# A change to a kernel

A Trainium2 kernel in Tile. Each change is traced through the code before it is run; then its result is given, and at the end why.

## The inputs

From the reference program:

~~~python
D_MODEL = 1024
BATCH = 1
SEQ = 256
DEPTH = 1
SB_WIDTH = D_MODEL // 2
SB_HEAD_DIM = 64
SB_HEADS = SB_WIDTH // SB_HEAD_DIM
SB_BLOCK = 128
HGRN_WIDTH = D_MODEL // 2
HGRN_HEAD_DIM = 128
HGRN_HEADS = HGRN_WIDTH // HGRN_HEAD_DIM
HGRN_CHUNK = 64
N_EXPERTS = 32
TOP_K = 4
D_FF = D_MODEL
SWIGLU_ALPHA = 1.702
SWIGLU_LIMIT = 7.0
EXPERT_BLOCK = 128
DEEPNORM_ALPHA = (2 * DEPTH) ** 0.25
DEEPNORM_BETA = (8 * DEPTH) ** -0.25
LN_EPS = 1e-5
RMS_EPS = 1e-6
IN_SPLITS = (SB_WIDTH, SB_WIDTH, SB_WIDTH, HGRN_WIDTH, HGRN_WIDTH, HGRN_WIDTH, HGRN_WIDTH, D_MODEL, D_MODEL)
IN_WIDTH = sum(IN_SPLITS)
GRID_W = 64
HEAD_DIM = 64
NA_HEADS = D_MODEL // 256
NA_WIDTH = NA_HEADS * HEAD_DIM
NA_KR_MAX = 8
NA_KC = 16
MLA_HEADS = D_MODEL // 128
MLA_NOPE = 64
MLA_ROPE = 32
MLA_V = 64
MLA_Q_RANK = 384
MLA_KV_RANK = 256
MLA_WIDTH = MLA_HEADS * MLA_V
ROPE_THETA = 10000.0
Q_BLOCK = 128
CONV_WIDTH = D_MODEL // 4
CONV_K = 3
D_MIX = NA_WIDTH + MLA_WIDTH + CONV_WIDTH
EPS = 1e-6
def setup_inputs(seed=0):
    out = dict(first_inputs(seed))
    for name, value in second_inputs(seed + 1).items():
        if name != "x":
            out[name + "_2"] = value
    return out
def setup_inputs(seed=0):
    import zlib
    import numpy as np
    out = dict(_drawn_inputs(seed))
    spreads = {}
    factors = {'hgrn_lb_logits': 8.0,
     'hgrn_norm_g': 6.514,
     'router_b': 6.779,
     'expert_b_up': 8.0,
     'expert_b_down': 8.0,
     'norm1_g_2': 3.602,
     'norm2_g_2': 3.8,
     'na_q_g_2': 8.0,
     'na_k_g_2': 8.0,
     'na_rpb_2': 8.0,
     'mla_q_a_g_2': 8.0,
     'mla_kv_a_g_2': 4.115,
     'mla_qn_g_2': 8.0,
     'mla_kn_g_2': 8.0,
     'mla_qr_g_2': 8.0,
     'mla_kr_g_2': 8.0,
     'conv_b_2': 64.0,
     'out_norm_g_2': 3.978}
    for name, (base, spread) in spreads.items():
        noise = np.random.default_rng([zlib.crc32(name.encode()), seed]).standard_normal(out[name].shape)
        drawn = base * np.exp(spread * noise) if base else spread * noise
        out[name] = __import__('jax').numpy.asarray(drawn.astype(out[name].dtype))
    for name, factor in factors.items():
        out[name] = (out[name] * factor).astype(out[name].dtype)
    return out
~~~

## The kernel

This version passes the check below. Parts that the changes do not touch are left out, as marked.

~~~python
import math
from contextlib import ExitStack, contextmanager
import numpy as np
import concourse.bass as bass
import concourse.tile as tile
from concourse import mybir
from concourse._compat import with_exitstack
F32 = mybir.dt.float32
F32R = mybir.dt.float32r
I32 = mybir.dt.int32
AF = mybir.ActivationFunctionType
OP = mybir.AluOpType
PSUM = bass.MemoryType.PSUM
P = 128
T = 256
D = 1024
# ... lines 17 to 21 left out
NE = 32
CAP = 64
def _const_blocks():
# ... lines 25 to 27 left out
    b["ident"] = (s == t)
# ... lines 29 to 32 left out
    for l in range(NL):
        same = (s >> l) == (t >> l)
        levels.append(same & np.where((t >> l) & 1, s <= t, s > t))
        smask.append(((t >> l) == (s >> l) + 1) & (((s >> l) & 1) == 0))
# ... lines 37 to 49 left out
    for k, v in b.items():
        v = np.asarray(v, np.float32)
        out.append(v)
        at[k] = (off, v.shape[1])
        off += v.shape[1]
    return np.ascontiguousarray(np.concatenate(out, 1)), at
# ... lines 56 to 62 stand in the diff
    _o += _w
NCOL = _o
def pack_cols(I):
    def c(a):
        return np.ascontiguousarray(np.asarray(a).reshape(-1, P).T)
    def rows(*parts):
        v = np.concatenate([np.asarray(p).reshape(-1) for p in parts])
        return np.concatenate([v, np.zeros(P - v.size, v.dtype)]).reshape(P, 1)
    nq, nk = np.asarray(I["na_q_g_2"])[0], np.asarray(I["na_k_g_2"])[0]
# ... lines 72 to 78 stand in the diff
def spread_rpb(rpb):
    i = np.arange(64)
    dc = np.clip(i[None, :] - i[:, None] + 15, 0, 30)
    return np.ascontiguousarray(np.asarray(rpb)[0][:, 4:11][:, :, dc].transpose(2, 0, 1, 3))
class Env:
    pass
def rsqrt(nc, dst, ms, eps, t, scale=1.0):
    nc.vector.tensor_scalar(t, ms, scale, eps, op0=OP.mult, op1=OP.add)
    nc.scalar.activation(dst, t, AF.Ln)
    nc.scalar.activation(dst, dst, AF.Exp, scale=-0.5)
    nc.vector.tensor_tensor(t, t, dst, op=OP.mult)
    nc.vector.scalar_tensor_tensor(t, t, -0.5, dst, op0=OP.mult, op1=OP.mult)
    nc.vector.scalar_tensor_tensor(dst, t, 1.5, dst, op0=OP.add, op1=OP.mult)
def split(nc, pool, src, tag, hi_eng="act", lo_eng="dve"):
    hi = pool.tile(list(src.shape), F32R, name=tag + "h")
    lo = pool.tile(list(src.shape), F32R, name=tag + "l")
    split_into(nc, hi, lo, src, hi_eng, lo_eng)
    return hi, lo
def split_into(nc, hi, lo, src, hi_eng="act", lo_eng="dve"):
    if hi_eng == "act":
        nc.scalar.activation(hi, src, AF.Copy)
    elif hi_eng == "dve":
        nc.vector.tensor_copy(hi, src)
    else:
        nc.gpsimd.tensor_copy(hi, src)
    e = nc.vector if lo_eng == "dve" else nc.gpsimd
    e.tensor_tensor(lo, src, hi, op=OP.subtract)
# ... lines 106 to 110 left out
def after(tc, *insts):
    with ExitStack() as ctx:
        for i in insts:
            ctx.enter_context(tc.issue_after(i.ins))
        yield
def setup(ctx, tc, A):
    nc = tc.nc
    E = Env()
    E.nc, E.tc = nc, tc
    E.w2, E.turn = None, 0
    E.w = ctx.enter_context(tc.tile_pool(name="w", bufs=NW))
    E.c = ctx.enter_context(tc.tile_pool(name="c", bufs=1))
    nc.scalar.preload_act_table_set("natural_log_exp_and_others")
    E.ident = E.c.tile([P, P], F32, name="ident")
    nc.sync.dma_start(E.ident, A["consts"][:, 0:P])
    E.cols = E.c.tile([P, NCOL], F32, name="cols")
    nc.sync.dma_start(E.cols, A["cols"])
    return E
def colv(E, name, i=0, n=1, r=slice(None)):
    o = COL[name][0] + i
    return E.cols[r, o:o + n]
def unit(E, src):
# ... lines 133 to 139 left out
    u = pool.tile(list(src.shape), F32, name=name)
    nc.sync.dma_start(u, src)
    return u
class Weights:
    def __init__(self, E, pool, srcs):
        self.E, self.pool, self.srcs, self.at, self.done, self.units = E, pool, srcs, 0, [], []
# ... lines 146 to 158 stand in the diff
        assert str(src) == str(self.srcs[i])
        self.at += 1
        self.ahead(i + 2)
        return self.done[i]
def row_bcast(E, pool, src, n, name, **kw):
    t = pool.tile([P, n], F32, name=name, **kw)
    E.nc.sync.dma_start(t, bass.AP(tensor=src.tensor, offset=src.offset, ap=[[0, P], [1, n]]))
    return t
class LayerNorm:
    def __init__(self, E, tm):
        self.E, self.tm = E, tm
        self.st = tm.tile([P, 2, 4, 6], F32, name="lnst", bufs=1)
    def chunk(self, h, i):
        for a in range(2):
            self.E.nc.vector.bn_stats(self.st[:, a, i], h[:, a, i * 256:(i + 1) * 256])
    def scales(self):
        nc, tm = self.E.nc, self.tm
        mv = tm.tile([P, 2, 2], F32, name="lnmv", bufs=1)
        rs = tm.tile([P, 2, 2], F32, name="lnrs", bufs=1)
        for a in range(2):
            nc.vector.bn_aggr(mv[:, a], self.st[:, a].rearrange("p a b -> p (a b)"))
        rsqrt(nc, rs[:, 0], mv[:, :, 1], 1e-5, rs[:, 1])
        self.mu, self.rs, self.nrs = mv[:, :, 0], rs[:, 0], rs[:, 1]
        nc.vector.tensor_scalar(self.nrs, self.rs, -1.0, None, op0=OP.mult)
    def normal(self, h, a, c):
        self.E.nc.vector.tensor_scalar(h[:, a, c], h[:, a, c], self.mu[:, a:a + 1], self.rs[:, a:a + 1],
                                       op0=OP.subtract, op1=OP.mult)
def phase_a(E, A, open_h1, experts):
    nc, tc = E.nc, E.tc
    with ExitStack() as ctx:
        al = ctx.enter_context(tc.tile_pool(name="al", bufs=1))
        sp2 = ctx.enter_context(tc.tile_pool(name="asp", bufs=4))
        tm = ctx.enter_context(tc.tile_pool(name="atm", bufs=2))
        pp = ctx.enter_context(tc.tile_pool(name="aps", bufs=2, space=PSUM))
# ... lines 193 to 202 left out
        wsplit = Weights(E, sp2, order)
        xsrc = A["x"][0].rearrange("(a p) d -> p a d", p=P)
        w0src = order[0].rearrange("(k p) c -> p k c", p=P)
        x = E.w.tile([P, 2, D], F32, name="u")
# ... lines 207 to 213 left out
        def turn_x(c):
            ps = pp.tile([P, 2, T], F32, name="one")
            for j in range(2):
                for a in range(2):
                    nc.tensor.transpose(ps[:, j, a * P:(a + 1) * P], x[:, a, (c + j) * P:(c + j + 1) * P], E.ident)
            split_into(nc, xTh[:, c:c + 2], xTl[:, c:c + 2], ps)
# ... lines 220 to 223 left out
        pf0 = pp.tile([P, 2, T], F32, name="pj")
        w0s = None
        for i in range(4):
            turn_x(2 * i)
            if i == 0:
                w0s = wsplit.split(w0, 8, 2)
                wsplit.units.append(w0)
                wsplit.done.append(w0s)
                wsplit.at = 1
# ... lines 233 to 235 left out
        wsplit.ahead(2)
        for k in (6, 7):
            mm_n(pf0, w0s, k)
        def proj_t(col):
            w = wsplit(win[:, col:col + 256])
            ps = pp.tile([P, 2, T], F32, name="pj")
# ... lines 242 to 245 left out
        def proj_n(col):
            w = wsplit(win[:, col:col + 256])
            ps = pp.tile([P, 2, T], F32, name="pj")
# ... lines 249 to 251 left out
        def sigm(e, ps):
            nc.scalar.activation(e, ps, AF.Exp, scale=-1.0)
# ... lines 254 to 267 left out
        ps = pp.tile([P, 4, P], F32, name="one")
# ... lines 269 to 475 left out
        def mod_step(n=1):
            for _ in range(n):
                M.step_sum(al2, pp, "one")
# ... lines 479 to 486 left out
            pss = [pp.tile([P, 2, T], F32, name="pj") for _ in range(2)]
# ... lines 488 to 499 left out
        for i in range(2):
# ... lines 501 to 506 left out
            if i == 0:
                x = unit(E, xsrc)
                ln = LayerNorm(E, tm)
# ... lines 510 to 515 left out
        X = experts()
# ... lines 517 to 538 left out
            ps = pp.tile([P, 2, T], F32, name="pj")
# ... lines 540 to 554 left out
        ps = pp.tile([P, 2, NE], F32, name="pj")
# ... lines 556 to 562 left out
def transpose_rows(E, pp, src, dst, tag, copy):
    nc = E.nc
    for c in range(0, 8, 2):
        ps = pp.tile([P, 2, T], F32, name=tag)
        for j in range(2):
            for a in range(2):
                nc.tensor.transpose(ps[:, j, a * P:(a + 1) * P], src[:, a, (c + j) * P:(c + j + 1) * P], E.ident)
        copy(dst, c, ps)
# ... lines 571 to 573 left out
        self.E, self.A, self.wup, self.wdn = E, A, A["expert_w_up"][0], A["expert_w_down"][0]
# ... lines 575 to 599 left out
        nc, E = self.E.nc, self.E
        nc.vector.tensor_tensor(self.grw, self.rw, colv(E, "l1g", 0, 8)[:, :, None].to_broadcast([P, 8, NE]),
                                op=OP.mult)
        ps = pp.tile([P, 2, NE], F32, name=tag)
# ... lines 604 to 606 left out
            nc.tensor.matmul(ps[:, 1], colv(E, "l1b", k).to_broadcast([P, P]), self.rw[:, k], start=False,
                             stop=(k == 7))
# ... lines 609 to 647 left out
    ps = pp.tile([P, 3, NE], F32, name="t")
# ... lines 649 to 671 left out
def phase_b(E, A, X, acc):
    nc, tc = E.nc, E.tc
    up_u, dn_u, bup, it = X.up_u, X.dn_u, X.bup, X.it
    with ExitStack() as ctx:
        b1 = ctx.enter_context(tc.tile_pool(name="b1", bufs=1))
        pp = ctx.enter_context(tc.tile_pool(name="bps", bufs=1, space=PSUM))
# ... lines 678 to 684 left out
        rp = octx.enter_context(tc.tile_pool(name="brt", bufs=1))
# ... lines 686 to 690 left out
        def scale_acc():
            lng = row_bcast(E, rp, A["ln1_g"], D, "lng")
            lnb = row_bcast(E, rp, A["ln1_b"], D, "lnb")
            for t in (lng, lnb):
                nc.scalar.activation(t, t, AF.Copy, scale=ALPHA)
            for a in range(2):
                e = nc.vector if a == 0 else nc.gpsimd
                e.tensor_tensor(acc[:, a], acc[:, a], lng, op=OP.mult)
                e.tensor_tensor(acc[:, a], acc[:, a], lnb, op=OP.add)
        def late():
            with after(tc, *sw_last, last_dg[0]):
# ... lines 702 to 704 left out
        def b_down():
            gT = b1.tile([NE, T], F32, name="gT")
            ps = pp.tile([P, 2, P], F32, name="t")
            for a in range(2):
                nc.tensor.transpose(ps[:NE, a], gates[:, a], E.ident)
            nc.scalar.activation(gT, ps[:NE], AF.Copy)
# ... lines 711 to 718 left out
        def prep_x(g):
# ... lines 720 to 730 left out
            for c in range(0, 8, 2):
# ... lines 732 to 740 left out
                for j in range(2):
                    g_, b_ = colv(E, "l1g", c + j), colv(E, "l1b", c + j)
                    if j == 0:
                        nc.scalar.activation(xg[:, c + j], ps[:, j], AF.Identity, bias=b_, scale=g_)
# ... lines 745 to 748 left out
        def prep_g(g):
            dg = Dm[g]
            for e in range(2):
                ps = pp.tile([P, 2, T], F32, name="t")
                for ee in range(2):
                    for a in range(2):
                        nc.tensor.transpose(ps[:, ee, a * P:(a + 1) * P],
                                            dg[:, a, 2 * e + ee].rearrange("p i s -> p (i s)"), E.ident)
                G = tm.tile([P, 2, T], F32, name="G", bufs=4)
                nc.scalar.activation(G, ps, AF.Copy)
                Gs[4 * g + 2 * e], Gs[4 * g + 2 * e + 1] = G[:, 0], G[:, 1]
        acts = {}
        def up(e):
# ... lines 762 to 764 left out
            sel_e = E.ident[0:NE, e:e + 1].to_broadcast([NE, CAP])
# ... lines 766 to 776 left out
        def dn(e):
            act = acts.pop(e)
            ps = pp.tile([P, 4, P], F32, name="t")
            for b in range(2):
                for j in range(2):
                    nc.tensor.transpose(ps[:, 2 * b + j], act[:, b, j * P:(j + 1) * P], E.ident)
            aT = tm.tile([P, 4, P], F32, name="aT")
            nc.scalar.activation(aT, ps, AF.Copy)
            y = pp.tile([P, 512], F32, name="y")
            for c in range(8):
                b, i, j = c // 4, (c // 2) % 2, c % 2
                for oh in range(2):
                    nc.tensor.matmul(y[oh * 64:(oh + 1) * 64], aT[:, 2 * b + j, i * 64:(i + 1) * 64],
                                     dn_u[e][c // 2][:, c % 2, oh * 512:(oh + 1) * 512], start=(c == 0), stop=(c == 7))
            ys = tm.tile([P, 512], F32, name="ys")
            nc.scalar.activation(ys, y, AF.Copy)
# ... lines 793 to 799 stand in the diff
        prep_x(0)
        ps = up(0)
        scale_acc()
        overflow(E, A, X, rp, pp, R, acc)
        octx.close()
        loaded = load_late(E, A, b1)
        tm = ctx.enter_context(tc.tile_pool(name="btm", bufs=2))
# ... lines 807 to 809 left out
        for e in range(1, NE + 1):
            if e == 2:
                late()
            if e < NE:
# ... lines 814 to 821 left out
def swiglu(nc, tm, ps, shape, n=""):
    g = tm.tile(shape, F32, name="swg" + n, bufs=1)
    s = tm.tile(shape, F32, name="sws" + n, bufs=1)
    l = tm.tile(shape, F32, name="swl" + n, bufs=1)
    act = tm.tile(shape, F32, name="act" + n)
    sl = (slice(None),) * (len(shape) - 1)
    nc.vector.tensor_scalar(g, ps[sl + (slice(0, None, 2),)], 7.0, None, op0=OP.min)
    sg = nc.scalar.activation(s, g, AF.Sigmoid, scale=1.702)
# ... lines 830 to 833 left out
def overflow(E, A, X, b1, pp, R, acc):
    nc, tc = E.nc, E.tc
    wup, wdn, bup = A["expert_w_up"][0], A["expert_w_down"][0], A["expert_b_up"][0]
    it = b1.tile([P, NE], F32, name="ite")
    nc.gpsimd.iota(it, pattern=[[1, NE]], base=0, channel_multiplier=0, allow_small_or_imprecise_dtypes=True)
# ... lines 839 to 842 left out
    with ExitStack() as ctx:
        tm = ctx.enter_context(tc.tile_pool(name="otm", bufs=1))
        with tc.If(nc.values_load(R.flag[0:1, 0:1], min_val=0, max_val=1) > 0):
            idr = tm.tile([P, P], F32R, name="idr")
            nc.scalar.activation(idr, E.ident, AF.Copy)
            hT = tm.tile([P, 8, T], F32, name="hT")
            for k in range(8):
# ... lines 850 to 854 left out
                nc.scalar.activation(hT[:, k], ps[:, 0], AF.Identity, bias=colv(E, "l1b", k), scale=colv(E, "l1g", k))
            with tc.For_i(0, NE, 1) as e:
                nc.vector.tensor_scalar(at, at, 1.0, None, op0=OP.add)
                for a in range(2):
                    w8 = tm.tile([P, NE], F32, name="w8")
# ... lines 860 to 864 left out
                    for b in range(2):
# ... lines 866 to 869 left out
                        for k in range(8):
                            u = tm.tile([P, D], F32, name="ou")
                            nc.sync.dma_start(u, wup[bass.ds(e, 1), k * P:(k + 1) * P, b * D:(b + 1) * D]
# ... lines 873 to 878 left out
                        for j in range(4):
                            nc.tensor.transpose(ps[:, j], act[:, j // 2, (j % 2) * P:(j % 2 + 1) * P], E.ident)
                        nc.scalar.activation(aT[:, 4 * b:4 * b + 4], ps, AF.Copy)
                    ys = [pp.tile([P, 512], F32, name=n) for n in ("y", "c")]
                    for c in range(8):
                        u = tm.tile([P, D], F32, name="ou")
# ... lines 885 to 890 left out
def load_late(E, A, tmp):
    nc = E.nc
    o, w = CAT["grp"]
    E.grp = E.late.tile([P, w], F32, name="kgrp")
# ... lines 895 to 905 left out
    E.bias = E.late.tile([P, 2, 4, T], F32, name="nabias")
# ... lines 907 to 912 left out
def prep_c(E, tmp, loaded):
# ... lines 914 to 921 left out
    E.cs = E.late.tile([P, 2, 2, 16], F32, name="cossin")
    magic = 1.5 * 2.0 ** 23
    c1 = 6.28125
    c2 = np.float32(2 * math.pi - c1)
    c2 = float((c2.view(np.uint32) & np.uint32(0xFFFFF000)).view(np.float32))
# ... lines 927 to 938 left out
    E.ropeC = E.late.tile([P, 2, 2, 32], F32, name="ropeC")
    E.ropeS = E.late.tile([P, 2, 2, 32], F32, name="ropeS")
# ... lines 941 to 946 left out
def prep_sin(E):
    nc = E.nc
    last = nc.scalar.activation(E.cs, E.cs, AF.Sin)
# ... lines 950 to 955 left out
def prep_mod(E, A):
    nc = E.nc
    E.mod = E.c.tile([P, 48], F32, name="mod")
    E.cact = E.c.tile([P, 8], F32, name="cact")
    e = E.c.tile([P, 8], F32, name="cacte")
    cv = colv(E, "c", 0, 8)
    nc.scalar.activation(e, cv, AF.Exp, scale=-1.0)
    nc.vector.tensor_scalar(e, e, 2.0 ** 62, None, op0=OP.min)
    nc.scalar.activation(e, e, AF.Ln, bias=1.0)
    nc.scalar.activation(e, e, AF.Exp, scale=-1.0)
    nc.vector.tensor_mul(E.cact, cv, e)
    E.one = E.c.tile([P, 1], F32, name="one1")
    nc.vector.memset(E.one, 1.0)
def prep_bias(E, loaded):
    ok = loaded[3]
    for a in range(2):
        b = E.bias[:, a].rearrange("p h (j w) -> p (h j) w", j=4)
        for i, op in ((0, OP.mult), (1, OP.add)):
            E.nc.gpsimd.tensor_tensor(b, b, ok[:, None, i * 64:(i + 1) * 64].to_broadcast([P, 16, 64]), op=op)
class Modulation:
    def __init__(self, E, A, thirds, rows):
        self.E, self.w, self.rows = E, A["w_ada_2"][0], rows
        self.todo = [(j, k) for j in thirds for k in range(8)]
    def load(self):
        if not self.todo:
            return None
        self.j, self.k = j, k = self.todo.pop(0)
        return unit(self.E, self.w[k * P:(k + 1) * P, j * 2048:(j + 1) * 2048])
    def step_sum(self, pool, pp, tag):
        nc, E = self.E.nc, self.E
        u = self.load()
# ... lines 987 to 989 left out
        if k == 0:
            self.acc = pool.tile([P, 2048], F32, name="moda")
            nc.scalar.activation(self.acc, u, AF.Copy, scale=E.cact[:, 0:1])
        else:
            nc.scalar.activation(u, u, AF.Copy, scale=E.cact[:, k:k + 1])
# ... lines 995 to 1001 left out
    def step_mm(self, pm, pp, tag):
        nc, E = self.E.nc, self.E
        u = self.load()
# ... lines 1005 to 1007 left out
        if k == 0:
            self.ps = pm.tile([P, 512], F32, name="modp")
# ... lines 1010 to 1014 left out
    def turn(self, src, pp, tag):
        nc, E, j = self.E.nc, self.E, self.j
        row = self.rows("modr")
        nc.gpsimd.memset(row, 0.0)
        for i in range(4):
            nc.scalar.activation(row[32 * i:32 * i + 1], src[32 * i:32 * i + 1], AF.Copy)
        ps = pp.tile([P, 4, P], F32, name=tag)
        for b in range(4):
            nc.tensor.transpose(ps[:, b], row[:, b * P:(b + 1) * P], E.ident)
        v = lambda t: t.rearrange("p (i b) -> p i b", b=4)
        nc.vector.tensor_tensor(v(E.mod[:, j * 16:(j + 1) * 16]), ps[:, :, 0:128:32].rearrange("p b i -> p i b"),
                                v(colv(E, "bada", j * 16, 16)), op=OP.add)
def phase_c(E, A, x1, out, tap):
    nc, tc = E.nc, E.tc
    with ExitStack() as ctx:
        c1 = ctx.enter_context(tc.tile_pool(name="c1", bufs=1))
        sp2 = ctx.enter_context(tc.tile_pool(name="csp", bufs=4))
        x1T = c1.tile([P, 8, T], F32, name="x1T")
        hTh = c1.tile([P, 8, T], F32R, name="hTh")
        hTl = c1.tile([P, 8, T], F32R, name="hTl")
# ... lines 1035 to 1044 left out
        wsplit = Weights(E, sp2, order)
        ab = c1.tile([P, 2, 8], F32, name="ab")
        def scale_ab(i):
            nc.vector.scalar_tensor_tensor(ab[:, i], E.mod[:, 8 + 24 * i:16 + 24 * i], 1.0,
                                           colv(E, "n1g" if i == 0 else "n2g", 0, 8), op0=OP.add, op1=OP.mult)
        scale_ab(0)
        mod = E.mod
        with ExitStack() as ctx2:
            c2 = ctx2.enter_context(tc.tile_pool(name="c2", bufs=1))
            tm = ctx2.enter_context(tc.tile_pool(name="ctm", bufs=2))
            pp = ctx2.enter_context(tc.tile_pool(name="cps", bufs=1, space=PSUM))
            pj_ctx = ctx2.enter_context(ExitStack())
            pj = pj_ctx.enter_context(tc.tile_pool(name="cpj", bufs=3, space=PSUM))
            pm_ = pj_ctx.enter_context(tc.tile_pool(name="cpm", bufs=1, space=PSUM))
            M = Modulation(E, A, (1, 2), lambda n: tm.tile([P, 512], F32, name=n, tag="gsq", bufs=3))
# ... lines 1060 to 1094 stand in the diff
                for k in range(8):
                    for a in range(2):
                        ts = slice(a * P, (a + 1) * P)
                        mm3(nc, ps[:, a], (hTh[:, k, ts], hTl[:, k, ts]), w(k, slice(0, 256)), k + a == 0, k + a == 8)
                return ps
            def proj_t(col):
                w = wsplit(win[:, col:col + 256])
                ps = pj.tile([P, 2, T], F32, name="pj")
                for k in range(8):
                    for j in range(2):
                        mm3(nc, ps[:, j], w(k, slice(j * P, (j + 1) * P)), (hTh[:, k], hTl[:, k]),
                            k + j == 0, k + j == 8)
                return ps
            def head_t(src, dst, width, heads, g, n):
                for h in range(0, heads, 2):
                    ps = pj.tile([P, 2, T], F32, name="pj")
                    for j in range(2):
                        for a in range(2):
                            nc.tensor.transpose(ps[:width, j, a * P:(a + 1) * P],
                                                src[:, a, (h + j) * width:(h + j + 1) * width], E.ident)
                    nc.scalar.activation(dst[:n, h:h + 2], ps[:n], AF.Copy, scale=g)
            def bc(r, n):
                return r[:, :, :, None].to_broadcast([P, 2, r.shape[2], n])
            gq = c2.tile([P, 1], F32, name="gq")
            nc.vector.tensor_scalar(gq, colv(E, "naq"), 0.125, None, op0=OP.mult)
            qn = c2.tile([P, 2, T], F32, name="qn")
            kn = c2.tile([P, 2, T], F32, name="kn")
            vna = c2.tile([P, 2, T], F32, name="vna")
            raw = c2.tile([P, 2, 768], F32, name="raw")
            ch = c2.tile([P, 5, T], F32R, name="ch", tag="mh")
            cl = c2.tile([P, 5, T], F32R, name="cl", tag="ml")
            vm = c2.tile([P, 2, 512], F32, name="vm", tag="lng")
            kc = c2.tile([P, 2, 8, 96], F32, name="kc")
            qc = c2.tile([P, 2, 8, 96], F32, name="qc")
            k3 = c2.tile([96, 8, T], F32, name="k3")
            q3 = c2.tile([96, 8, T], F32, name="q3")
            X = mybir.AxisListType.X
            def qk_norm(col):
                ps = proj_n(col)
                sq = tm.tile([P, 2, T], F32, name="gsq", bufs=3)
                nc.scalar.activation(sq, ps, AF.Square)
                st = tm.tile([P, 3, 2, 4], F32, name="st4")
                nc.vector.tensor_reduce(st[:, 0], sq.rearrange("p a (h d) -> p a h d", d=64), op=OP.add, axis=X)
                rsqrt(nc, st[:, 1], st[:, 0], 1e-6, st[:, 2], 1.0 / 64)
                nc.vector.tensor_tensor(sq.rearrange("p a (h d) -> p a h d", d=64),
                                        ps.rearrange("p a (h d) -> p a h d", d=64), bc(st[:, 1], 64), op=OP.mult)
                return sq
            def c_raw(i):
                nc.scalar.activation(raw[:, :, i * 256:(i + 1) * 256], proj_n(768 + i * 256), AF.Copy)
            def rope(dst, x, heads, i):
# ... lines 1145 to 1150 left out
                nc.vector.tensor_tensor(dst, x, y, op=OP.add)
            def c_norm():
                ss = tm.tile([P, 3, 2, 3], F32, name="css", bufs=1)
                parts = ((0, 384), (384, 640), (640, 672))
                for i, (c0, c1_) in enumerate(parts):
                    for a in range(2):
                        sq = tm.tile([P, 2, T], F32, name="gsq", bufs=3)
                        n = c1_ - c0
                        nc.scalar.activation(sq.rearrange("p a b -> p (a b)")[:, :n], raw[:, a, c0:c1_], AF.Square,
                                             scale=n ** -0.5, accum_out=ss[:, 0, a, i:i + 1])
                rsqrt(nc, ss[:, 1], ss[:, 0], 1e-6, ss[:, 2])
                for i, (c0, c1_) in enumerate(parts):
# ... lines 1163 to 1168 left out
            def c_t(js):
                for j in js:
                    ps = pj.tile([P, 2, T], F32, name="pj")
                    for a in range(2):
                        nc.tensor.transpose(ps[:, 0, a * P:(a + 1) * P], raw[:, a, j * P:(j + 1) * P], E.ident)
                    g = colv(E, "qag", j) if j < 3 else colv(E, "kvag", j - 3)
                    nc.scalar.activation(ch[:, j], ps[:, 0], AF.Copy, scale=g)
                    nc.vector.scalar_tensor_tensor(cl[:, j], ps[:, 0], g, ch[:, j], op0=OP.mult, op1=OP.subtract)
            def ukv(w, a):
                ts = slice(a * P, (a + 1) * P)
                for i in range(2):
                    ps = pj.tile([P, 4, P], F32, name="pj")
# ... lines 1181 to 1183 left out
                    nc.scalar.activation(vm[:, a, i * 256:(i + 1) * 256].rearrange("p (h d) -> p h d", d=64),
                                         ps[:, :, 64:], AF.Copy)
                    sq = tm.tile([P, 4, 64], F32, name="gsq", bufs=3)
                    nc.scalar.activation(sq, ps[:, :, :64], AF.Square)
                    st = tm.tile([P, 3, 4], F32, name="st5")
                    nc.vector.tensor_reduce(st[:, 0], sq, op=OP.add, axis=X)
# ... lines 1190 to 1193 left out
            def uq(hh):
                w = wsplit(wuq[:, hh * 384:(hh + 1) * 384])
                h4 = slice(4 * hh, 4 * hh + 4)
                for a in range(2):
                    ts = slice(a * P, (a + 1) * P)
                    pq = pj.tile([P, 512], F32, name="pj")
# ... lines 1200 to 1204 left out
                    st = tm.tile([P, 3, 2, 4], F32, name="st4")
# ... lines 1206 to 1216 left out
            def mix_norm(c, src):
# ... lines 1218 to 1220 left out
                def rest():
                    pm = pp.tile([P, 512], F32, name="t")
                    nc.tensor.matmul(pm[:, :T], E.grp, sq, start=True, stop=True)
                    rs = tm.tile([P, T], F32, name="mrs", bufs=1)
                    rsqrt(nc, rs, pm[:, :T], 1e-6, sq)
                    nc.vector.scalar_tensor_tensor(m, src, colv(E, "ong", c), rs, op0=OP.mult, op1=OP.mult)
                    split_into(nc, mh[:, c], ml[:, c], m)
                return rest
            cx = c2.tile([P, 2, T], F32, name="cx", tag="raw")
            cb = c2.tile([P, 2, T], F32, name="cb")
            cu = c2.tile([P, 2, T + 2], F32, name="cu", tag="lnb")
            def conv_a():
                nc.scalar.activation(cx, proj_t(1440), AF.Copy)
            def conv_b():
                nc.scalar.activation(cb, proj_t(1696), AF.Copy)
            def conv_c():
# ... lines 1237 to 1239 left out
                for j in range(2):
                    m = mix[:, 6 + j]
                    cw = lambda i: colv(E, "convw", 2 * i + j)
                    nc.vector.tensor_scalar(m, cu[:, j, 0:T], cw(0), colv(E, "convb", j), op0=OP.mult, op1=OP.add)
                    nc.vector.scalar_tensor_tensor(m, cu[:, j, 1:T + 1], cw(1), m, op0=OP.mult, op1=OP.add)
                    nc.vector.scalar_tensor_tensor(m, cu[:, j, 2:T + 2], cw(2), m, op0=OP.mult, op1=OP.add)
                    nc.vector.tensor_mul(m, m, cb[:, j])
                    rests.append(mix_norm(6 + j, m))
# ... lines 1248 to 1253 left out
            mod_step(2)
            c_t((3, 4, 0))
            nk = qk_norm(256)
            mod_step(2)
            c_t((1, 2))
            head_t(nq, qn, P, 2, gq, P)
            wkv = wsplit(wkv_)
            ukv(wkv, 0)
            mod_step()
            head_t(nk, kn, P, 2, colv(E, "nak"), P)
            ukv(wkv, 1)
            mod_step()
            uq(0)
            nc.scalar.activation(vna, proj_n(512), AF.Copy)
            mod_step()
            uq(1)
            mod_step()
            head_t(kc.rearrange("p a h d -> p a (h d)"), k3, 96, 8, colv(E, "kcat", r=slice(0, 96)), 96)
            rope(qc[:, :, :, 64:96], qr, 8, 0)
            PR, PV = {}, {}
            def score(i):
                ps = pp.tile([P, 2, T], F32, name="s", bufs=2)
                if i < 4:
                    hp, r = i // 2, slice((i % 2) * 64, (i % 2) * 64 + 64)
                    for a in range(2):
                        nc.tensor.matmul(ps[:, a], qn[r, hp, a * P:(a + 1) * P], kn[r, hp], start=(a == 0), stop=(a == 1))
                    s = tm.tile([P, 2, T], F32, name="sb", tag="gsq", bufs=3)
                    nc.vector.tensor_tensor(s, ps, E.bias[:, :, i], op=OP.add)
                    scale = 1.0
                else:
                    h = i - 4
                    for a in range(2):
                        nc.tensor.matmul(ps[:, a], q3[:, h, a * P:(a + 1) * P], k3[:, h], start=(a == 0), stop=(a == 1))
                    s, scale = ps, 96.0 ** -0.5
                pr = tm.tile([P, 2, T], F32, name="pr")
                st = tm.tile([P, 2, 2], F32, name="ast")
                nc.vector.tensor_reduce(st[:, 0], s, op=OP.max, axis=X, negate=True)
                if scale != 1.0:
                    nc.vector.tensor_scalar(st[:, 0], st[:, 0], scale, None, op0=OP.mult)
                for a in range(2):
                    nc.scalar.activation(pr[:, a], s[:, a], AF.Exp, bias=st[:, 0, a:a + 1], scale=scale,
                                         accum_out=st[:, 1, a:a + 1])
                nc.vector.reciprocal(st[:, 1], st[:, 1])
                for a in range(2):
                    nc.vector.tensor_scalar(pr[:, a], pr[:, a], st[:, 1, a:a + 1], None, op0=OP.mult)
                PR[i] = pr
            def turn(i):
                pt = pp.tile([P, 2, T], F32, name="t")
                for b in range(2):
                    for a in range(2):
                        nc.tensor.transpose(pt[:, b, a * P:(a + 1) * P], PR[i][:, a, b * P:(b + 1) * P], E.ident)
                pT = tm.tile([P, 2, T], F32, name="pT")
                nc.scalar.activation(pT, pt, AF.Copy)
                PV[i] = pT
            def weigh(i):
                if i % 2 == 0:
                    PV["o"] = pp.tile([P, 512], F32, name="o")
                po = PV["o"][(i % 2) * 64:(i % 2) * 64 + 64, :T]
                v, h = (vna, i) if i < 4 else (vm, i - 4)
                for b in range(2):
                    nc.tensor.matmul(po, v[:, b, h * 64:h * 64 + 64], PV[i][:, b], start=(b == 0), stop=(b == 1))
                if i % 2:
# ... lines 1316 to 1322 stand in the diff
                for k in range(2):
                    for c in range(8):
                        mm3(nc, wacc[c // 2][:, c % 2], w(k, slice(c * P, (c + 1) * P)), (mh[:, c0 + k], ml[:, c0 + k]),
                            first and k + c % 2 == 0, False)
            def open_wacc():
                pj_ctx.close()
                wp = ctx2.enter_context(tc.tile_pool(name="cwo", bufs=1, space=PSUM))
                wacc.extend(wp.tile([P, 2, T], F32, name=f"wo{i}") for i in range(4))
            later = []
            fill = {
# ... lines 1333 to 1339 stand in the diff
            }
            score(0)
            score(1)
            for i in range(12):
                if i in fill:
                    fill[i]()
                if i < 4:
                    mod_step()
# ... lines 1348 to 1351 left out
                later = weigh(i)
                for f in due:
                    f()
            for f in later:
                f()
# ... lines 1357 to 1363 stand in the diff
            for c in range(8):
                ps = wacc[c // 2][:, c % 2]
                for k in range(2):
                    mm3(nc, ps, w(k, slice(c * P, (c + 1) * P)), (mh[:, 4 + k], ml[:, 4 + k]), False, k + c % 2 == 2)
                if c % 2:
                    for cc in (c - 1, c):
                        nc.vector.scalar_tensor_tensor(x1T[:, cc], wacc[cc // 2][:, cc % 2], mod[:, 16 + cc:17 + cc],
                                                       x1T[:, cc], op0=OP.mult, op1=OP.add)
                        nc.scalar.activation(sqs[:, cc], x1T[:, cc], AF.Square)
            for c in range(8):
                nc.tensor.matmul(pm[:, :T], m1024, sqs[:, c], start=(c == 0), stop=(c == 7))
            r2 = c2.tile([P, T], F32, name="r2", tag="cb")
            rsqrt(nc, r2, pm[:, :T], 1e-6, sqs[:, 0])
# ... lines 1377 to 1384 stand in the diff
            c3 = ctx2.enter_context(tc.tile_pool(name="c3", bufs=1))
            tm = ctx2.enter_context(tc.tile_pool(name="dtm", bufs=2))
            ah = c3.tile([P, 22, T], F32R, name="ah")
            al = c3.tile([P, 22, T], F32R, name="al")
            with tc.tile_pool(name="dps", bufs=2, space=PSUM) as pp:
                for i in range(11):
                    pss = []
                    for base in (0, FF):
                        w = wsplit(wgu[:, base + i * 256:base + (i + 1) * 256])
                        ps = pp.tile([P, 2, T], F32, name="gu%d" % (base > 0))
                        for k in range(8):
                            for j in range(2):
                                mm3(nc, ps[:, j], w(k, slice(j * P, (j + 1) * P)), (hTh[:, k], hTl[:, k]),
                                    k + j == 0, k + j == 8)
                        pss.append(ps)
# ... lines 1400 to 1402 left out
                    split_into(nc, ah[:, 2 * i:2 * i + 2], al[:, 2 * i:2 * i + 2], s)
            with tc.tile_pool(name="eps", bufs=1, space=PSUM) as pp:
                pd = [pp.tile([P, 2, T], F32, name=f"pd{i}") for i in range(4)]
                for i in range(11):
                    w = wsplit(wd[i * 256:(i + 1) * 256, :])
                    for k in range(2):
                        kk = 2 * i + k
                        for c in range(8):
                            mm3(nc, pd[c // 2][:, c % 2], w(k, slice(c * P, (c + 1) * P)), (ah[:, kk], al[:, kk]),
                                kk + c % 2 == 0, kk + c % 2 == 22)
                o = c3.tile([P, 2, D], F32, name="o")
                for c in range(8):
                    nc.vector.scalar_tensor_tensor(x1T[:, c], pd[c // 2][:, c % 2], mod[:, 40 + c:41 + c], x1T[:, c],
                                                   op0=OP.mult, op1=OP.add)
                for a in range(2):
                    for c in range(0, 8, 4):
                        ps = pp.tile([P, 4, P], F32, name="t", bufs=2)
                        for j in range(4):
                            nc.tensor.transpose(ps[:, j], x1T[:, c + j, a * P:(a + 1) * P], E.ident)
                        nc.scalar.activation(o[:, a, c * P:(c + 4) * P], ps.rearrange("p a b -> p (a b)"), AF.Copy)
                    nc.sync.dma_start(out[0, a * P:(a + 1) * P, :], o[:, a])
_SMALL = ("hgrn_norm_g", "c_2", "norm1_g_2", "norm2_g_2", "na_q_g_2", "na_k_g_2", "mla_q_a_g_2", "mla_kv_a_g_2",
          "mla_qn_g_2", "mla_qr_g_2", "mla_kn_g_2", "mla_kr_g_2", "conv_w_2", "conv_b_2", "out_norm_g_2", "b_ada_2",
          "na_rpb_2", "ln1_g", "ln1_b")
_INS = ["x", "w_in", "hgrn_lb_logits", "w_branch_sb", "w_branch_hgrn", "w_out", "ln1_g", "ln1_b", "router_w",
        "router_b", "expert_w_up", "expert_b_up", "expert_w_down", "expert_b_down", "ln2_g", "ln2_b", "positions_2",
        "w_ada_2", "w_in_2", "mla_w_uq_2", "mla_w_ukv_2", "w_out_2", "w_gu_2", "w_down_2"]
@with_exitstack
def kernel_body(ctx, tc, A, out):
    nc = tc.nc
    E = setup(ctx, tc, A)
    prep_mod(E, A)
    wctx = ExitStack()
    X = []
    def open_h1():
        acc = ctx.enter_context(tc.tile_pool(name="h1p", bufs=1, side="right")).tile([P, 2, D], F32, name="acc")
        X.append(wctx.enter_context(tc.tile_pool(name="bc", bufs=1, side="right")))
        E.w2 = wctx.enter_context(tc.tile_pool(name="w2", bufs=NW2, side="right"))
        return acc
    acc, X = phase_a(E, A, open_h1, lambda: Experts(E, A, X[0]))
    E.late = ctx.enter_context(tc.tile_pool(name="late", bufs=1))
    phase_b(E, A, X, acc)
    wctx.close()
    E.w2 = None
# ... lines 1447 to 1449 left out
def kernel(**inputs):
# ... lines 1451 to 1458 left out
    arrays, A = {}, {}
    for name, a in given.items():
        arrays[f"in_{name}_dram"] = a
        A[name] = nc.dram_tensor(f"in_{name}_dram", a.shape, mybir.dt.from_np(a.dtype), kind="ExternalInput").ap()
    out = nc.dram_tensor("out_0_dram", (1, T, D), F32, kind="ExternalOutput").ap()
# ... lines 1464 to 1467 left out
~~~

## The check

Each version is built for the chip and then run in the instruction-level simulator with its race detector on. The run must end, and the outputs must be finite and agree with the reference within bounds. A version can fail by a data race, a semaphore race, a deadlock, NaN or inf, wrong values, a read of memory that it has not written, or a refusal by the build. The simulator fills memory that was never written with NaN and refuses most reads of bytes that still belong to an earlier tile. Tile gives a tile its slot at its first write; tiles of one tag take their slots in the order in which the code first writes them, while other ready work may be reordered; a deadlock over slots is found when the kernel is built. The race detector takes semaphore waits and drains, with what follows from them, as order. Queue order serves between TensorE's matmuls and transposes, except in the row-tile case below; on another engine it does not order a compute instruction's write after an earlier compute instruction's read, whatever the distance. It also counts as data races, when nothing orders them, two engines on one PSUM bank and 32-partition quadrant, reads included; two matmuls from different row tiles of one tiling mode into one bank and quadrant; and two Pool instructions in which different Q7 cores both read or both write the same 16 partitions, the cores being counted from each operand's start partition. A wait on an engine's compute instruction covers its earlier compute instructions. Most reads of SBUF or PSUM bytes last written under another tensor's name are refused, padding included.

## Change 1, to the kernel above

~~~diff
--- before.py
+++ after.py
@@ -56,7 +56,7 @@
 CONSTS, CAT = _const_blocks()
 NSMALL = CAT["smask"][0]
 _COLS = [("hng", 4), ("c", 8), ("n1g", 8), ("n2g", 8), ("naq", 1), ("nak", 1), ("qag", 3), ("kvag", 2), ("qcat", 1),
-         ("kcat", 1), ("convw", 6), ("convb", 2), ("ong", 8), ("bada", 48), ("l1g", 8), ("l1b", 8)]
+         ("kcat", 1), ("convw", 6), ("convb", 2), ("ong", 8), ("bada", 48), ("l1g", 8), ("l1b", 8), ("l2g", 8), ("l2b", 8)]
 COL, _o = {}, 0
 for _n, _w in _COLS:
     COL[_n] = (_o, _w)
@@ -72,7 +72,8 @@
     cols = [c(I["hgrn_norm_g"]), c(I["c_2"]), c(I["norm1_g_2"]), c(I["norm2_g_2"]), rows(nq, nq), rows(nk, nk),
             c(I["mla_q_a_g_2"]), c(I["mla_kv_a_g_2"]), rows(I["mla_qn_g_2"], np.ones(32, np.float32)),
             rows(I["mla_kn_g_2"], np.ones(32, np.float32)), c(I["conv_w_2"]), c(I["conv_b_2"]), c(I["out_norm_g_2"]),
-            c(I["b_ada_2"]), c(I["ln1_g"]), c(I["ln1_b"])]
+            c(I["b_ada_2"]), c(I["ln1_g"]), c(I["ln1_b"]),
+            c(I["ln2_g"]), c(I["ln2_b"])]
     return np.ascontiguousarray(np.concatenate(cols, 1))
 def pack_rope(I):
     return np.ascontiguousarray(np.concatenate([np.asarray(I["mla_qr_g_2"]), np.asarray(I["mla_kr_g_2"])], 0))
@@ -146,13 +147,13 @@
     def load(self, n):
         while len(self.units) < min(n, len(self.srcs)):
             self.units.append(unit(self.E, self.srcs[len(self.units)].rearrange("(k p) c -> p k c", p=P)))
-    def ahead(self, n):
+    def ahead(self, n, lo_eng="dve"):
         self.load(n)
         while len(self.done) < min(n, len(self.srcs)):
             u = self.units[len(self.done)]
-            self.done.append(self.split(u, u.shape[1], (u.shape[1] + 1) // 2))
-    def split(self, u, kk, n):
-        parts = [split(self.E.nc, self.pool, u[:, i:min(i + n, kk)], "s") for i in range(0, kk, n)]
+            self.done.append(self.split(u, u.shape[1], (u.shape[1] + 1) // 2, lo_eng))
+    def split(self, u, kk, n, lo_eng="dve"):
+        parts = [split(self.E.nc, self.pool, u[:, i:min(i + n, kk)], "s", lo_eng=lo_eng) for i in range(0, kk, n)]
         return lambda k, c: tuple(t[:, k % n, c] for t in parts[k // n])
     def __call__(self, src):
         i = self.at
@@ -793,7 +794,7 @@
             for a in range(2):
                 for oh in range(2):
                     r = slice(oh * 64, (oh + 1) * 64)
-                    pc = pp.tile([P, 512], F32, name="c", bufs=1)
+                    pc = pp.tile([P, 512], F32, name="c" if e < NE - 1 else "cgty"[2 * a + oh])
                     nc.tensor.matmul(pc, Gs[e][r, a * P:(a + 1) * P], ys[r], start=True, stop=True)
                     c = slice(oh * 512, (oh + 1) * 512)
                     nc.vector.tensor_tensor(acc[:, a, c], acc[:, a, c], pc, op=OP.add)
@@ -1060,35 +1061,47 @@
             def mod_step(n=1):
                 for _ in range(n):
                     M.step_mm(pm_, pp, "t")
-            lng = row_bcast(E, c2, A["ln2_g"], D, "lng")
-            lnb = row_bcast(E, c2, A["ln2_b"], D, "lnb")
+            wsplit.load(1)
+            mod_step(3)
             ln = LayerNorm(E, tm)
             for i in range(4):
                 ln.chunk(x1, i)
             ln.scales()
-            for a in range(2):
-                e = nc.vector if a == 0 else nc.gpsimd
-                ln.normal(x1, a, slice(0, D))
-                for i in range(2):
-                    c = slice(i * 512, (i + 1) * 512)
-                    e.tensor_mul(x1[:, a, c], x1[:, a, c], lng[:, c])
-                    e.tensor_add(x1[:, a, c], x1[:, a, c], lnb[:, c])
-            if tap:
-                tap("x1", x1)
-            hn = c2.tile([P, 2, D], F32, name="hn", tag="mixT")
-            for a in range(2):
-                st = tm.tile([P, 3], F32, name="st")
-                nc.scalar.activation(hn[:, a], x1[:, a], AF.Square, accum_out=st[:, 0:1])
-                rsqrt(nc, st[:, 1:2], st[:, 0:1], 1e-6, st[:, 2:3], 1.0 / D)
-                nc.vector.tensor_scalar(hn[:, a], x1[:, a], st[:, 1:2], None, op0=OP.mult)
-            def ev(d, c, ps):
+            for i in range(2):
+                for a in range(2):
+                    ln.normal(x1, a, slice(i * 512, (i + 1) * 512))
+            m1024 = c2.tile([P, P], F32, name="m1024")
+            nc.gpsimd.memset(m1024, 1.0 / D)
+            sqs = c2.tile([P, 8, T], F32, name="sqs", tag="q3")
+            pm = pp.tile([P, 512], F32, name="t")
+            def mean_sq(c):
+                nc.scalar.activation(sqs[:, c:c + 2], x1T[:, c:c + 2], AF.Square)
+                for cc in (c, c + 1):
+                    nc.tensor.matmul(pm[:, :T], m1024, sqs[:, cc], start=(cc == 0), stop=(cc == 7))
+            for c in range(0, 8, 2):
+                ps = pj.tile([P, 2, T], F32, name="pj")
                 for j in range(2):
-                    h = tm.tile([P, T], F32, name="hev")
-                    nc.vector.tensor_scalar(h, ps[:, j], ab[:, 0, c + j:c + j + 1], mod[:, c + j:c + j + 1],
-                                            op0=OP.mult, op1=OP.add)
-                    split_into(nc, hTh[:, c + j], hTl[:, c + j], h)
-            mod_step(4)
-            transpose_rows(E, pj, hn, None, "pj", ev)
+                    for a in range(2):
+                        nc.tensor.transpose(ps[:, j, a * P:(a + 1) * P], x1[:, a, (c + j) * P:(c + j + 1) * P], E.ident)
+                for j in range(2):
+                    g, b = colv(E, "l2g", c + j), colv(E, "l2b", c + j)
+                    if j == 0:
+                        nc.scalar.activation(x1T[:, c + j], ps[:, j], AF.Identity, bias=b, scale=g)
+                    else:
+                        nc.vector.tensor_scalar(x1T[:, c + j], ps[:, j], g, b, op0=OP.mult, op1=OP.add)
+                if c:
+                    mean_sq(c - 2)
+            mean_sq(6)
+            wsplit.ahead(1, "pool")
+            r1 = c2.tile([P, T], F32, name="r1", tag="cb")
+            rsqrt(nc, r1, pm[:, :T], 1e-6, sqs[:, 0])
+            def shift_split(c, h, sh):
+                nc.scalar.activation(hTh[:, c], h, AF.Identity, bias=sh)
+                nc.vector.scalar_tensor_tensor(hTl[:, c], h, sh, hTh[:, c], op0=OP.add, op1=OP.subtract)
+            for c in range(8):
+                h = tm.tile([P, T], F32, name="hev")
+                nc.vector.scalar_tensor_tensor(h, x1T[:, c], ab[:, 0, c:c + 1], r1, op0=OP.mult, op1=OP.mult)
+                shift_split(c, h, mod[:, c:c + 1])
             def proj_n(col):
                 w = wsplit(win[:, col:col + 256])
                 ps = pj.tile([P, 2, T], F32, name="pj")
@@ -1316,7 +1329,6 @@
                     nc.vector.tensor_copy(mix[:, i // 2], PV["o"][:, :T])
                     return [mix_norm(i // 2, mix[:, i // 2])]
                 return []
-            m1024 = c2.tile([P, P], F32, name="m1024", tag="kn")
             wacc = []
             def w_out(c0, first=False):
                 w = wsplit(wo[c0 * P:(c0 + 2) * P, :])
@@ -1333,7 +1345,6 @@
                 0: conv_a, 1: conv_b,
                 2: lambda: head_t(qc.rearrange("p a h d -> p a (h d)"), q3, 96, 8, colv(E, "qcat", r=slice(0, 96)), 96),
                 3: lambda: later.extend(conv_c()),
-                4: lambda: transpose_rows(E, pj, x1, x1T, "pj", lambda d, c, ps: nc.scalar.activation(d[:, c:c + 2], ps, AF.Copy)),
                 6: lambda: (open_wacc(), w_out(6, True)),
                 7: lambda: w_out(0),
                 10: lambda: w_out(2),
@@ -1357,7 +1368,6 @@
             if tap:
                 tap("mix", mix)
             scale_ab(1)
-            nc.vector.memset(m1024, 1.0 / D)
             sqs = c2.tile([P, 8, T], F32, name="sqs", tag="q3")
             w = wsplit(wo[4 * P:6 * P, :])
             pm = pp.tile([P, 512], F32, name="t")
@@ -1377,8 +1387,7 @@
             for c in range(8):
                 h = tm.tile([P, T], F32, name="hev")
                 nc.vector.scalar_tensor_tensor(h, x1T[:, c], ab[:, 1, c:c + 1], r2, op0=OP.mult, op1=OP.mult)
-                nc.vector.tensor_scalar(h, h, mod[:, 24 + c:25 + c], None, op0=OP.add)
-                split_into(nc, hTh[:, c], hTl[:, c], h)
+                shift_split(c, h, mod[:, 24 + c:25 + c])
             if tap:
                 tap("x2T", x1T)
         with ExitStack() as ctx2:
~~~

### Trace

1. The hunks in diff order.
   - `_COLS` gains `l2g` and `l2b` (8 each). `NCOL` grows by 16 columns, so `E.cols` grows by 64 bytes.
   - `pack_cols` appends `c(I["ln2_g"])` and `c(I["ln2_b"])`.
   - `Weights.ahead` and `Weights.split` take `lo_eng`.
   - In `dn`, `pc` keeps tag `c`, except in the last expert, where it takes `c`, `g`, `t`, `y` in turn.
   - The phase C head drops `lng`, `lnb`, `hn` and the row scaling, and calls `wsplit.load(1)` and `mod_step(3)` where `mod_step(4)` stood. It adds `m1024`, an early `sqs` (tag `q3`), an early `pm` (tag `t`), `r1` (tag `cb`), transposes straight into `x1T`, and `shift_split`.
   - The old `m1024` tile with tag `kn`, its memset, and `fill[4]` go.
   - The last hunk puts `shift_split` in place of the add and split.

2. Columns. The order in `_COLS` is `..., l1g, l1b, l2g, l2b`, and the pack list has the same order. A length of 1024 through `reshape(-1, P).T` gives [128, 8], so `colv(E, "l2g", c + j)` is feature block c+j, matching the transposed rows. `_SMALL` is unchanged, so nothing is decided there. `ln2_g` does stand in `_INS`.

3. `lo_eng="pool"`. `wsplit.ahead(1, "pool")` splits an SBUF unit: the high part is an ACT copy and the low part is `nc.gpsimd.tensor_tensor(lo, src, hi, subtract)`. All operands are in SBUF, so the Trainium skill's PSUM page rule that GpSimd cannot touch PSUM is kept. The later `wsplit(...)` finds `units` and `done` of length 1 and goes on with `ahead(2)`.

4. `dn(31)`. With (a, oh) = (0,0), (0,1), (1,0), (1,1) the tags are c, g, t, y. Tag t was last read by the copy into `aT`. Tag y was last read by the copy into `ys`, on which every `pc` matmul depends. Do two row tiles meet in one bank? r=0:64 writes c and t, r=64:128 writes g and y: four tiles, four banks. The lines that would show tag `g` elsewhere in `bps` are left out. For earlier experts `c` has one slot and each reuse waits for the DVE add.

5. Phase C head, arithmetic. `ln.normal` runs on four pieces of [128, 512] of `x1`. Each transpose group of four fills one bank of `pj`: 2 × 256 × 4 = 2048 bytes. For c=0, j=0 is written to `x1T[:, 0]` by ACT and j=1 to `x1T[:, 1]` by DVE, both reading the same `pj` tile. Two engines reading one bank could collide, but Tile serialises two engines on one bank within a tensor. At c=2, `mean_sq(0)` squares blocks 0 and 1; the last call is `mean_sq(6)`. `start` holds at cc=0 only, `stop` at cc=7, and `m1024` holds 1/D, so `pm` becomes the mean square on every partition. That agrees with the removed per-row square sum divided by D.

6. Tags and slots.
   - `q3`: the first `sqs` is 8 × 256 × 4 = 8192 bytes, as large as `q3`. Write order is early `sqs`, `q3` at fill 2, late `sqs`. The early one is last touched by `rsqrt`.
   - `cb`: `r1` (1024 bytes), then `cb` (2048), then `r2`; `r1` is last read in the eight-step `h` loop.
   - `t` in `cps`: the early `pm` is finished by `rsqrt`. Does `turn` of the modulation ask for it within that lifetime? The first three steps are k=0, 1, 2 and the transposes belong to k=7, so no cycle forms.
   - `lng` and `lnb` now hold only `vm` and `cu`, each written before it is read.

7. `shift_split`. ACT writes `h + sh` rounded to F32R, then DVE writes `(h + sh) - hTh`. It is the same pair as before. Columns `mod[:, 0:8]` and `ab[:, 0]` come from third 0, made in phase A. The `fill[4]` transposes are replaced, because `x1T` already holds the layer-normed rows before the w_out additions.

8. The number of modulation steps. `M = Modulation(E, A, (1, 2), ...)` sets `todo` to 2 × 8 = 16 pairs. Each `mod_step()` calls `step_mm`, whose `load` pops one. Printed calls after the head:
   - `mod_step(2)` before `c_t((3, 4, 0))`: 2
   - `mod_step(2)` after `nk`: 4
   - after `ukv(wkv, 0)`: 5
   - after `ukv(wkv, 1)`: 6
   - after the copy to `vna`: 7
   - after `uq(1)`: 8
   - in the loop at i = 0, 1, 2, 3: 12

   The old head gave 4, and 4 + 12 = 16, exactly the list. The new head gives 3, and 3 + 12 = 15. Could a call in the left-out lines 1248 to 1253 or 1348 to 1351 make up the difference? Nothing printed shows one, and the old printed total already empties `todo`.

9. Following 15 steps. Steps 1 to 8 take (1, 0) to (1, 7), so third 1 is turned into `mod[:, 16:32]`. Steps 9 to 15 take (2, 0) to (2, 6). The pair (2, 7) stays in `todo`: its matmuls are never issued, and the turn of a finished third, `v(E.mod[:, j * 16:(j + 1) * 16])` with j=2, is not reached. That turn is the only printed writer of `E.mod[:, 32:48]`. `E.mod` lies in pool `c` with one buffer, and `prep_mod` sets no value in it.

10. The readers. `scale_ab(1)` reads `E.mod[:, 8 + 24:16 + 24]`, which is columns 32 to 39, after the loop. The final residual reads `mod[:, 40 + c:41 + c]`, columns 40 to 47. Columns 16 to 31 (gate and `24 + c` shift) are present. The first bad read is therefore `scale_ab(1)`, on bytes that nothing wrote; the simulator holds NaN there.

11. Weighing. Steps 2 to 7 give no fault in the printed lines. The step count fails on every schedule, since it is a Python-time count: 16 needed, 15 printed. The forecast is a read of never-written `E.mod[:, 32:40]` in `scale_ab(1)`, with NaN as its visible trace. The remaining doubt is an unseen `mod_step` in the left-out lines.

Verdict before the run: it reads memory that it has not written, or goes out of bounds (chance of passing: 30 in 100).

### Result

The version read memory that it had not written, or went out of bounds.

~~~text
RuntimeError: Attempt to read data for sbuf tensor mod_66 (id: 8) accessed memory that's uninitialized
~~~

## Trying a fix

Steps 8 to 10 found it: `mod_66` is the tile `E.mod`, whose columns 32 to 47 stay unwritten because 15 steps leave the pair (2, 7) in `todo`. The message names no column. Restoring the head's fourth step keeps every later turn at its old place.

~~~diff
--- before.py
+++ after.py
@@ -1063,5 +1063,5 @@
                     M.step_mm(pm_, pp, "t")
             wsplit.load(1)
-            mod_step(3)
+            mod_step(4)
             ln = LayerNorm(E, tm)
             for i in range(4):
~~~

Four steps in the head and twelve later make 16, so both turns run and columns 16 to 47 are written before `scale_ab(1)`. The head takes one more `u` slot beside the preloaded weight unit, but each step consumes its unit, so no cycle is expected. The first turn still comes after the early `pm` in tag `t`. A race or value fault behind the stopped run remains possible, yet less likely than a pass. Chance of passing: 86 in 100.

The patched version passed the check.

The pass confirms that one more step in the head closes the gap: 4 + 12 = 16 pairs, so the last third is computed; this is a cure. It gives up the trimmed head step, and no other printed place needs mending. That each step consumes its unit, and when `turn` runs, rest on left-out lines of `step_mm`. The patched version was not run on a chip, and no hunk was tested alone.

## Why change 1 failed

The deciding rule is the check's: a version can fail by a read of memory that it has not written. Before the change, the four steps in the head and the twelve later ones emptied the queue exactly, so the last third was finished before its readers. The message does not name the reader; `scale_ab(1)` is likely. On a chip (not run) the code itself settles harm: the second scale and final gate would come from stale bytes.

The trace in hindsight. The forecast was right. Step 8 decided it, and steps 9 and 10 place the gap correctly. Step 1 is false in "where `mod_step(4)` stood": the old call stood just before `transpose_rows`, after the row scaling, while `mod_step(3)` stands ahead of `LayerNorm`; the count is unaffected. Step 7's "It is the same pair as before" holds for the high and low values up to rounding, but not for the instructions: before, DVE finished the add and `split_into` ran an `AF.Copy` and a plain subtract; now ACT uses `AF.Identity` with a bias and DVE adds and subtracts in one instruction. That is harmless here. Steps 6 and 9 rest on left-out lines of `step_mm` for when `turn` runs, and step 7 on left-out lines for third 0. The results settle the doubt in step 8: no unseen `mod_step` made up the difference, and the patched version passed with one more step.

To carry over. When a change moves or trims calls that each consume one item of a queue built in Python, count the calls against the queue's length, then check who writes the last group before its first reader.
